# Placement of the extra-form tiles and timing of the deferred norm-2 work and the DRAM weight sums in the gated feed-forward loop

A Trainium2 kernel in Tile, reviewed for correctness before it was run.

## The reference

~~~python
import math
import jax, jax.numpy as jnp
from jax import lax
import numpy as np
D_MODEL = 1024
BATCH = 1
SEQ = 256
DEPTH = 1
MEM_LEN = 256
POOL_WIDTH = D_MODEL // 2
POOL_WINDOWS = (2, 4, 8, 16)
POOL_GROUP = POOL_WIDTH // len(POOL_WINDOWS)
ATTN_WIDTH = D_MODEL - POOL_WIDTH
ATTN_HEAD_DIM = 64
ATTN_HEADS = ATTN_WIDTH // ATTN_HEAD_DIM
IN_WIDTH = POOL_WIDTH + 3 * ATTN_WIDTH
MOBA_BLOCK = 256
MOBA_TOPK = 3
Q_CHUNK = 16
XATTN_HEADS = 4
XATTN_HEAD_DIM = D_MODEL // XATTN_HEADS
D_FF = -(-8 * D_MODEL // (3 * 256)) * 256
DEEPNORM_ALPHA = (2.0 * DEPTH) ** 0.25
DEEPNORM_BETA = (8.0 * DEPTH) ** -0.25
LN_EPS = 1e-5
kernel_name = "hymba_pool_moba_deepnorm_layer"
def layer_norm(x, g, b):
    xf = x.astype(jnp.float32)
    mu = jnp.mean(xf, axis=-1, keepdims=True)
    var = jnp.mean(jnp.square(xf - mu), axis=-1, keepdims=True)
    return ((xf - mu) * lax.rsqrt(var + LN_EPS) * g + b).astype(x.dtype)
def multiscale_pool(u, w_pool, pool_scale):
    B_, S_, _ = u.shape
    uf = u.astype(jnp.float32)
    cs = jnp.pad(jnp.cumsum(uf, axis=1), ((0, 0), (1, 0), (0, 0)))
    t = jnp.arange(S_)
    groups = []
    for g, w in enumerate(POOL_WINDOWS):
        sl = slice(g * POOL_GROUP, (g + 1) * POOL_GROUP)
        c_hi = cs[:, 1:, sl]
        c_lo = jnp.pad(cs[:, :S_ + 1 - w, sl], ((0, 0), (w - 1, 0), (0, 0)))
        count = jnp.minimum(t + 1, w).astype(jnp.float32)[None, :, None]
        groups.append((c_hi - c_lo) / count - uf[..., sl])
    pooled = jnp.stack(groups, axis=2)
    mixed = jnp.einsum('bsgc,gcd->bsgd', pooled, w_pool.astype(jnp.float32))
    return (mixed.reshape(B_, S_, POOL_WIDTH) * pool_scale).astype(u.dtype)
def moba_attention(q, k, v):
    B_, S_, H, Dh = q.shape
    nb = -(-S_ // MOBA_BLOCK)
    s_pad = nb * MOBA_BLOCK
    pad = ((0, 0), (0, s_pad - S_), (0, 0), (0, 0))
    q, k, v = [jnp.pad(a, pad).transpose(0, 2, 1, 3) for a in (q, k, v)]
    kb = k.reshape(B_, H, nb, MOBA_BLOCK, Dh)
    vb = v.reshape(B_, H, nb, MOBA_BLOCK, Dh)
    k_mean = jnp.mean(kb.astype(jnp.float32), axis=3)
    topk = min(MOBA_TOPK, nb - 1)
    scale = ATTN_HEAD_DIM ** -0.5
    n_chunks = -(-S_ // Q_CHUNK)
    gather_blocks = jax.vmap(jax.vmap(lambda tab, ix: tab[ix]))
    def chunk_fn(ci):
        q0 = ci * Q_CHUNK
        blk = q0 // MOBA_BLOCK
        qc = lax.dynamic_slice_in_dim(q, q0, Q_CHUNK, axis=2)
        k_own = lax.dynamic_slice_in_dim(k, blk * MOBA_BLOCK, MOBA_BLOCK, axis=2)
        v_own = lax.dynamic_slice_in_dim(v, blk * MOBA_BLOCK, MOBA_BLOCK, axis=2)
        qpos = q0 + jnp.arange(Q_CHUNK)
        kpos = blk * MOBA_BLOCK + jnp.arange(MOBA_BLOCK)
        s_own = jnp.einsum('bhqd,bhkd->bhqk', qc, k_own,
                           preferred_element_type=jnp.float32) * scale
        s_own = jnp.where(kpos[None, :] <= qpos[:, None], s_own, -jnp.inf)
        if topk > 0:
            gate = jnp.einsum('bhqd,bhnd->bhqn', qc.astype(jnp.float32), k_mean)
            gate = jnp.where(jnp.arange(nb) < blk, gate, -jnp.inf)
            _, idx = lax.top_k(gate, topk)
            valid = idx < blk
            k_sel = gather_blocks(kb, idx)
            v_sel = gather_blocks(vb, idx)
            s_sel = jnp.einsum('bhqd,bhqnkd->bhqnk', qc, k_sel,
                               preferred_element_type=jnp.float32) * scale
            s_sel = jnp.where(valid[..., None], s_sel, -jnp.inf)
            s_sel = s_sel.reshape(B_, H, Q_CHUNK, topk * MOBA_BLOCK)
            p = jax.nn.softmax(jnp.concatenate([s_sel, s_own], axis=-1), axis=-1)
            p_sel = p[..., :topk * MOBA_BLOCK].reshape(B_, H, Q_CHUNK, topk, MOBA_BLOCK)
            p_own = p[..., topk * MOBA_BLOCK:]
            o = (jnp.einsum('bhqnk,bhqnkd->bhqd', p_sel.astype(v.dtype), v_sel,
                            preferred_element_type=jnp.float32)
                 + jnp.einsum('bhqk,bhkd->bhqd', p_own.astype(v.dtype), v_own,
                              preferred_element_type=jnp.float32))
        else:
            p_own = jax.nn.softmax(s_own, axis=-1)
            o = jnp.einsum('bhqk,bhkd->bhqd', p_own.astype(v.dtype), v_own,
                           preferred_element_type=jnp.float32)
        return o.astype(q.dtype)
    out = lax.map(chunk_fn, jnp.arange(n_chunks))
    out = out.transpose(1, 0, 3, 2, 4).reshape(B_, n_chunks * Q_CHUNK, H, Dh)
    return out[:, :S_]
def memory_cross_attention(h, mem, w_xq, w_xkv, w_xo):
    B_, S_, D = h.shape
    M = mem.shape[1]
    q = (h @ w_xq).reshape(B_, S_, XATTN_HEADS, XATTN_HEAD_DIM)
    kv = mem @ w_xkv
    k = kv[..., :D].reshape(B_, M, XATTN_HEADS, XATTN_HEAD_DIM)
    v = kv[..., D:].reshape(B_, M, XATTN_HEADS, XATTN_HEAD_DIM)
    s = jnp.einsum('bshd,bmhd->bhsm', q, k,
                   preferred_element_type=jnp.float32) * (XATTN_HEAD_DIM ** -0.5)
    p = jax.nn.softmax(s, axis=-1)
    o = jnp.einsum('bhsm,bmhd->bshd', p.astype(v.dtype), v).reshape(B_, S_, D)
    return o @ w_xo
def swiglu(h, w_gate, w_up, w_down):
    return (jax.nn.silu(h @ w_gate) * (h @ w_up)) @ w_down
def setup_inputs(seed: int = 0) -> dict:
    key = jax.random.key(seed)
    ks = jax.random.split(key, 20)
    f32 = jnp.float32
    nrm = lambda k, shape, s: jax.random.normal(k, shape, f32) * s
    L, D = DEPTH, D_MODEL
    return {
        "x": nrm(ks[0], (BATCH, SEQ, D), 1.0),
        "mem": nrm(ks[1], (BATCH, MEM_LEN, D), 1.0),
        "w_in": nrm(ks[2], (L, D, IN_WIDTH), D ** -0.5),
        "w_pool": nrm(ks[3], (L, len(POOL_WINDOWS), POOL_GROUP, POOL_GROUP), POOL_GROUP ** -0.5),
        "pool_scale": 1.0 + nrm(ks[4], (L, POOL_WIDTH), 0.02),
        "w_out": nrm(ks[5], (L, D, D), D ** -0.5 * DEEPNORM_BETA),
        "ln1_g": 1.0 + nrm(ks[6], (L, D), 0.02),
        "ln1_b": nrm(ks[7], (L, D), 0.02),
        "w_xq": nrm(ks[8], (L, D, D), D ** -0.5),
        "w_xkv": nrm(ks[9], (L, D, 2 * D), D ** -0.5),
        "w_xo": nrm(ks[10], (L, D, D), D ** -0.5 * DEEPNORM_BETA),
        "ln2_g": 1.0 + nrm(ks[11], (L, D), 0.02),
        "ln2_b": nrm(ks[12], (L, D), 0.02),
        "w_gate": nrm(ks[13], (L, D, D_FF), D ** -0.5),
        "w_up": nrm(ks[14], (L, D, D_FF), D ** -0.5),
        "w_down": nrm(ks[15], (L, D_FF, D), D_FF ** -0.5 * DEEPNORM_BETA),
        "ln3_g": 1.0 + nrm(ks[16], (L, D), 0.02),
        "ln3_b": nrm(ks[17], (L, D), 0.02),
    }
def reference(x, mem, w_in, w_pool, pool_scale, w_out, ln1_g, ln1_b, w_xq, w_xkv, w_xo,
              ln2_g, ln2_b, w_gate, w_up, w_down, ln3_g, ln3_b):
    B_, S_, _ = x.shape
    h = x
    for l in range(DEPTH):
        z = h @ w_in[l]
        u = z[..., :POOL_WIDTH]
        q = z[..., POOL_WIDTH:POOL_WIDTH + ATTN_WIDTH].reshape(B_, S_, ATTN_HEADS, ATTN_HEAD_DIM)
        k = z[..., POOL_WIDTH + ATTN_WIDTH:POOL_WIDTH + 2 * ATTN_WIDTH].reshape(B_, S_, ATTN_HEADS, ATTN_HEAD_DIM)
        v = z[..., POOL_WIDTH + 2 * ATTN_WIDTH:].reshape(B_, S_, ATTN_HEADS, ATTN_HEAD_DIM)
        pool_out = multiscale_pool(u, w_pool[l], pool_scale[l])
        attn_out = moba_attention(q, k, v).reshape(B_, S_, ATTN_WIDTH)
        mix = jnp.concatenate([pool_out, attn_out], axis=-1) @ w_out[l]
        h = layer_norm(DEEPNORM_ALPHA * h + mix, ln1_g[l], ln1_b[l])
        h = layer_norm(DEEPNORM_ALPHA * h + memory_cross_attention(h, mem, w_xq[l], w_xkv[l], w_xo[l]),
                       ln2_g[l], ln2_b[l])
        h = layer_norm(DEEPNORM_ALPHA * h + swiglu(h, w_gate[l], w_up[l], w_down[l]),
                       ln3_g[l], ln3_b[l])
    return h
_drawn_inputs = setup_inputs
def setup_inputs(seed=0):
    import zlib
    import numpy as np
    out = dict(_drawn_inputs(seed))
    spreads = {}
    factors = {'pool_scale': 8.0,
     'ln1_b': 2.761,
     'ln2_g': 2.728,
     'ln2_b': 2.769,
     'ln3_g': 2.861,
     'ln3_b': 2.874}
    for name, (base, spread) in spreads.items():
        noise = np.random.default_rng([zlib.crc32(name.encode()), seed]).standard_normal(out[name].shape)
        drawn = base * np.exp(spread * noise) if base else spread * noise
        out[name] = __import__('jax').numpy.asarray(drawn.astype(out[name].dtype))
    for name, factor in factors.items():
        out[name] = (out[name] * factor).astype(out[name].dtype)
    return out
~~~

## The kernel before

This version passed the check below.

Parts that the change does not touch are left out, as marked.

~~~python
from contextlib import ExitStack
import concourse.bass as bass
import concourse.tile as tile
from concourse import mybir
from concourse.masks import make_identity
from concourse._compat import with_exitstack
F32 = mybir.dt.float32
F32R = mybir.dt.float32r
AF = mybir.ActivationFunctionType
OP = mybir.AluOpType
AX = mybir.AxisListType
P = 128
D = 1024
S = 256
T = S // P
KD = D // P
CW = 256
HD = 64
XH = 4
DFF = 2816
FB = DFF // P
NFC = DFF // CW
WINDOWS = (2, 4, 8, 16)
PADW = 16
ALPHA = 2.0 ** 0.25
EPS = 1e-5
NEG = -3.0e38
RAW_BUFS, W_BUFS, LATE_BUFS = 7, 8, 1
A8_BUFS = 11
PR_BUFS = 6
BUSY = 7
MIXED = (2, 0)
CROSSED = (0, 1)
SINGLE = (2, 3, 6, 7)
DOWN = (1, 2, 3, 4, 5, 6, 7, 8, 10, 0, 9)
SUMMED = DOWN[:-2]
LAST = DOWN[-2:]
ROWS = (5, 6)
ALL = slice(None)
CUT = 640
def r32(t):
    return t.bitcast(F32)
class Stream:
    def __init__(self, nc, raw_pool, pool):
        self.nc, self.raw_pool, self.pool = nc, raw_pool, pool
        self.fourth, self.held_raw = {}, {}
        self.src, self.raws, self.tiles, self.homes = [], [], [], []
# ... lines 48 to 50 left out
        self.cuts, self.casts = {}, {}
        self.homes_of, self.slots = {"ring": pool}, [[-1, "ring"] for _ in range(W_BUFS)]
        self.ahead, self.unsplit, self.apart = W_BUFS, [], False
    def add(self, src, parts=2):
# ... lines 55 to 68 left out
    def fetch(self, upto, queue):
        while len(self.raws) < min(upto, len(self.src)):
# ... lines 71 to 76 left out
            else:
                raw = self.raw_pool.tile(self.shape(i), F32, tag="raw", name=f"w{i}r")
# ... lines 79 to 84 left out
    def shape(self, i):
        if i in self.fourth:
            i = self.fourth[i]
        return list(self.src[i].shape)
    def widen(self, kind, pool):
        self.homes_of[kind] = pool
        self.slots.append([-1, kind])
        self.ahead += 1
# ... lines 93 to 105 left out
    def cast(self):
# ... lines 107 to 114 left out
        if kind in ("last", "acts"):
            _, n, width = shape = self.shape(i)
            both = self.homes_of[kind].tile([P, 2 * n, width], F32R, name=f"w{i}b", tag="a8")
            hi, lo = both[:, :n], both[:, n:]
        else:
            hi, lo = (self.homes_of[kind].tile(self.shape(i), F32R, name=f"w{i}{part}", **tag)
# ... lines 121 to 133 left out
    def low(self):
        if self.unsplit:
            i, hi, lo, s = self.unsplit.pop(0)
            self.nc.vector.tensor_sub(lo[:, :, s], self.raws[i][:, :, s], r32(hi[:, :, s]))
            self.fetch_ahead()
    def prepare(self, upto):
# ... lines 140 to 171 left out
):
    nc = tc.nc
    cp = ctx.enter_context(tc.tile_pool(name="const", bufs=1))
    dram = ctx.enter_context(tc.tile_pool(name="dram", bufs=1, space=bass.MemoryType.DRAM))
    rp = ctx.enter_context(tc.tile_pool(name="raw", bufs=RAW_BUFS, side="right"))
    wp = ctx.enter_context(tc.tile_pool(name="weights", bufs=W_BUFS))
    ap = ctx.enter_context(tc.tile_pool(name="acts", bufs=A8_BUFS))
    sp = ctx.enter_context(tc.tile_pool(name="small", bufs=3))
    pa = ctx.enter_context(tc.tile_pool(name="pacc", bufs=4, space=bass.MemoryType.PSUM))
    pb = ctx.enter_context(tc.tile_pool(name="pmisc", bufs=4, space=bass.MemoryType.PSUM))
    ctx.enter_context(tc.manual_schedule())
    early = ctx.enter_context(ExitStack())
    ep = early.enter_context(tc.tile_pool(name="early", bufs=1))
    def a8(name, dt=F32):
        return ap.tile([P, KD, S], dt, tag="a8", name=name)
    def bank(name):
        return pb.tile([P, 512], F32, tag="b", name=name)
    def accbank(name):
        return pa.tile([P, 512], F32, tag="acc", name=name)
# ... lines 191 to 198 left out
    c_qk = []
    for k in range(KD):
        if k < 3:
            first = [ws.add(block(w_qkv, (2 * k + j) * P * 512, (1, 512)), 1)[0] for j in range(2)]
            c_qk.append(range(first[0], first[1] + 1))
        else:
            c_qk.append(ws.add(block(w_qkv, k * P * 1024, (2, 512)), 1))
    c_v = [ws.add(block(w_qkv, (KD + i) * P * 1024, (2, 512)), 1) for i in range(KD // 2)]
    ws.cuts[0] = [(slice(0, 256), nc.scalar), (slice(256, 512), nc.scalar)]
    ws.casts[0] = [[slice(0, 128), slice(128, 256)], [slice(256, 512)]]
    c_u = [cols(w_u, c) for c in range(2)]
    c_xk = [cols(w_xk, c) for c in range(4)]
    mix_z = dram.tile([P, 2, len(MIXED), 512], F32, name="mix_z")
    mix_w = dram.tile([P, len(MIXED), 512], F32, name="mix_w")
# ... lines 213 to 219 left out
    c_one = [rows(w_out, k, 0) for k in SINGLE]
    c_xv = [rows(w_xkv, k, D) for k in range(KD)]
    c_xq = [cols(w_xq, c) for c in range(4)]
    xo_z = dram.tile([P, 2, len(CROSSED), 512], F32, name="xo_z")
    xo_w = dram.tile([P, len(CROSSED), 512], F32, name="xo_w")
# ... lines 225 to 232 left out
    c_xo[1]["o"] = c_xo[0]["o"]
    c_xone = [rows(w_xo, k, 0) for k in range(2 * len(CROSSED), KD)]
    gs_z = dram.tile([P, 2, KD // 2, 512], F32, name="gs_z")
    gs_w = dram.tile([P, KD // 2, 512], F32, name="gs_w")
    c_gu, c_gs = {}, [{} for _ in range(KD // 2)]
    for c in range(NFC):
        if c not in ROWS:
            c_gu[c] = ws.add(w_gu[c], 4)
        elif c == ROWS[0]:
            for j in range(KD // 2):
                c_gs[j]["y"] = ws.add(w_gs[:, 0:2, j, :], 1)[0]
                if j % 2 == 0:
# ... lines 245 to 247 left out
    sum_z = dram.tile([P, 2, len(SUMMED), 512], F32, name="sum_z")
    sum_w = dram.tile([P, len(SUMMED), 512], F32, name="sum_w")
    c_dn = {}
    for j, c in enumerate(SUMMED):
        add = {"y": lambda: ws.add(w_sum[:, 0:2, j, :], 1)[0],
               "o": lambda: ws.add(w_sum[:, 3, j:min(j + 2, len(SUMMED)), :], 1)[0],
# ... lines 254 to 261 left out
    xt = ap.tile([P, T, D], F32, tag="a8", name="xt")
    class Both:
        def __init__(self, name):
            self.tiles = [ap.tile([P, KD // 2, 2, S], F32R, tag="a8", name=f"{name}{i}") for i in range(2)]
# ... lines 266 to 274 left out
    def load_x():
        for t in range(T):
            nc.sync.dma_start(xt[:, t, :], x[t * P:(t + 1) * P, :])
    xr = a8("xr")
    home = [ap.tile([P, 4, 512], F32, tag="a8", name=f"wr{i}") for i in range(2)]
    ws.homes = [home[0][:, n:n + 1, :] for n in range(4)]
# ... lines 281 to 286 left out
    def load_mem():
        mr.append(a8("mr"))
        nc.sync.dma_start(mr[0], mem_t)
    def split_mem(k):
        split(*mT.parts(k, 4), mr[0][:, k:k + 4, :])
    pool_w = ep.tile([P, 4 * P + 4], F32, name="pool_w")
# ... lines 293 to 296 left out
    def load_norm(tag, i, v):
        def load():
            if i not in gbs:
                gbs[i] = ap.tile([P, 2, D], F32, tag="a8", name=f"gb{i}")
# ... lines 301 to 311 left out
    def load_first():
        gbs[1] = ap.tile([P, 2, D], F32, tag="a8", name="gb1")
# ... lines 314 to 319 left out
    turned = cp.tile([P, 2, KD], F32, name="turned")
# ... lines 321 to 329 left out
    THIRD = len(SUMMED) // 3
# ... lines 331 to 333 left out
    def begin_second(i):
        js = slice(i * THIRD, (i + 1) * THIRD)
        nc.sync.dma_start(sum_w[:, js], w_sum[:, 1, js])
    for i, c in enumerate((1, 2, 8)):
        ws.before(c_gu[c][0], lambda i=i: begin_sums(i))
        ws.before(c_gu[c][2], lambda i=i: begin_second(i))
    def add_to(dst, src):
        nc.gpsimd.dma_start(dst, src, accum_op=OP.add, max_dma_last_dim=8192)
    def add_quarters(i):
        js = slice(i * THIRD, (i + 1) * THIRD)
        add_to(sum_z[:, :, js], w_sum[:, 2:4, js])
        add_to(sum_w[:, js], sum_z[:, 1, js])
    ident = cp.tile([P, P], F32, name="ident")
    nc.vector.memset(ident, 0.0)
    make_identity(nc, ident, nomemset=True)
    ident_r = cp.tile([P, P], F32R, name="ident_r")
    nc.vector.tensor_copy(ident_r, ident)
    tri = ep.tile([P, S], F32, name="tri")
    nc.vector.memset(tri, 0.0)
    nc.gpsimd.affine_select(
        out=tri[:, P:], in_=tri[:, P:], compare_op=OP.is_ge, fill=NEG, base=0,
        pattern=[[-1, P]], channel_multiplier=1,
    )
    cnt = ep.tile([P, PADW], F32, name="cnt")
    nc.gpsimd.iota(cnt, pattern=[[1, PADW]], base=1, channel_multiplier=0,
                   allow_small_or_imprecise_dtypes=True)
    mhalf = cp.tile([P, 96], F32, name="mhalf")[:, 0:1]
    nc.vector.memset(mhalf, -0.5)
    upad = ep.tile([P, 4, PADW + S], F32, name="upad")
    nc.vector.memset(upad[:, :, :PADW], 0.0)
    fac = ep.tile([P, 4, PADW], F32, name="fac")
# ... lines 365 to 369 left out
    def pair(hl, *ix):
        return hl[0][ix], hl[1][ix]
    def proj_both(pss, numbers, yT, group=KD):
        for k0 in range(0, KD, group):
            for k in range(k0, k0 + group):
                hi, _ = ws.get(numbers, k)
                for b, ps in enumerate(pss):
                    nc.tensor.matmul(ps, hi[:, b * P:(b + 1) * P], yT.both(k), start=k == 0, stop=False,
                                     skip_group_check=True)
                yield
            for k in range(k0, k0 + group):
                _, lo = ws.parts_of(numbers, k)
                for b, ps in enumerate(pss):
                    nc.tensor.matmul(ps[:, S:], lo[:, b * P:(b + 1) * P], yT.pair(k)[0], start=False,
                                     stop=k == KD - 1, skip_group_check=True)
                ws.done(numbers, k)
                if ws.pace == 1:
                    ws.next()
                yield
    def proj_n(pss, numbers, yT, last=True):
        for k in range(KD):
            for t, ps in pss.items():
                three(ps, yT.pair(k, slice(t * P, (t + 1) * P)), ws.get(numbers, k), k == 0, k == KD - 1)
            if last:
                ws.done(numbers, k)
# ... lines 395 to 420 left out
    def split(h, l, ps):
        nc.scalar.copy(h, ps)
        nc.vector.tensor_sub(l, ps, r32(h))
    def split_scaled(h, l, ps, scale):
        nc.scalar.mul(h, ps, scale)
        nc.vector.scalar_tensor_tensor(l, ps, scale, r32(h), op0=OP.mult, op1=OP.subtract)
    def transpose_tok(dst, tok, t, k0, copy=None):
        ps = bank("tp")
# ... lines 429 to 435 left out
    def transpose_unit(dst, tok, t, k0, y):
# ... lines 437 to 445 left out
        yield
        nc.vector.tensor_sub(lo, y, r32(hi))
    qkT = a8("qkT")
    qT, kT = qkT[:, 0:4, :], qkT[:, 4:8, :]
    def keep_busy(n):
# ... lines 451 to 463 left out
    def product_qk(k):
        x_hi, x_lo = xT.pair(k)
        first, last = k == 0, k == KD - 1
        def part(i):
            hl = ws.parts_of(c_qk[k], i // 4)
# ... lines 469 to 501 left out
    keep_busy(BUSY)
    for k in range(2, KD, 2):
        ws.before_split(c_qk[k][0], lambda k=k: split_xt(k))
    load_xt(0, 1)
# ... lines 506 to 512 left out
    load_xt(6)
    for g, w in enumerate(WINDOWS):
        nc.vector.tensor_scalar(fac[:, g, :], cnt, float(w), 1.0 / w, op0=OP.min, op1=OP.mult)
    nc.vector.reciprocal(fac, fac)
    x0_hi, x0_lo = xT.pair(0)
    nc.vector.tensor_copy(x0_hi, xr[:, 0, :])
    nc.vector.tensor_sub(x0_lo, xr[:, 0, :], r32(x0_hi))
    ws.prepare(2)
    split_xt(1, 1)
    ws.held = False
    for k in range(KD):
        ws.held = k >= 6
        product_qk(k)
    ws.held = False
    def exps(dst, src, mx, sign=1.0):
        sm = sp.tile([P, 2], F32, name="sm", bufs=6)
        for j in range(2):
            nc.scalar.activation(dst[:, j, :], src[:, j, :], AF.Exp, bias=mx[:, j:j + 1], scale=sign,
                                 accum_out=sm[:, j:j + 1])
        return sm
    def scaled(dst, sm):
        nc.vector.reciprocal(sm, sm)
        for j in range(2):
            nc.vector.tensor_scalar(dst[:, j, :], dst[:, j, :], sm[:, j:j + 1], None, op0=OP.mult)
    def negmax(src):
        mx = sp.tile([P, 2], F32, name="mx", bufs=6)
# ... lines 539 to 541 left out
    def scores(hq, t):
# ... lines 543 to 551 left out
        for j in range(2):
            pr = sp.tile([P, 2, S], F32, name="pr", bufs=PR_BUFS)[:, :, :w]
            mx = sp.tile([P, 2], F32, name="mx", bufs=6)
# ... lines 555 to 558 left out
            probs[hq, t, j] = pr
        for pr, sm in todo:
            scaled(pr, sm)
    cT = ap.tile([P, 2, 4, S], F32R, tag="a8", name="cT")
    forms = ap.tile([P, len(MIXED), 8, P], F32, tag="a8", name="forms")
# ... lines 564 to 573 left out
    def mix_forms(i):
        t = ap.tile([P, 2, 8, P], F32R, tag="a8", name=f"mix{i}")
        mixed[i] = t[:, 0], t[:, 1]
        split(*mixed[i], forms[:, i])
    def probs_t(hp):
# ... lines 579 to 585 left out
        sb = sp.tile([P, 2, 512], F32, name="sb", tag="pair", bufs=3)
# ... lines 587 to 590 left out
    vt = sp.tile([P, T, 512], F32, name="vt", tag="pair", bufs=3)
# ... lines 592 to 605 left out
    def windows(c):
        cur, n = upad[:, 2 * c:2 * c + 2, :], 1
        for j, g in enumerate((2 * c, 2 * c + 1)):
            while n < WINDOWS[g]:
                nxt = ep.tile([P, 2, PADW + S], F32, name="win", bufs=4)
                nc.gpsimd.tensor_add(nxt[:, j:, 2 * n - 1:], cur[:, j:, 2 * n - 1:], cur[:, j:, n - 1:PADW + S - n])
                cur, n = nxt, 2 * n
            sums[g] = cur[:, j, :]
            nc.gpsimd.tensor_mul(sums[g][:, PADW:2 * PADW], sums[g][:, PADW:2 * PADW], fac[:, g, :])
    def pool_diff(g):
        pl = upad[:, g, PADW:]
        nc.vector.scalar_tensor_tensor(pl, sums[g][:, PADW:], 1.0 / WINDOWS[g], pl, op0=OP.mult, op1=OP.subtract)
    def mix_pool(g):
# ... lines 619 to 622 left out
        if lo is not None:
            nc.vector.scalar_tensor_tensor(lo, pm[:, :S], psc[:, g:g + 1], r32(hi),
                                           op0=OP.mult, op1=OP.subtract)
    def do_v():
# ... lines 627 to 631 left out
    def do_u():
        for c in range(2):
            pss = [accbank("pu") for _ in range(2)]
            yield from proj_both(pss, c_u[c], xT)
            for f, ps in enumerate(pss):
                y = upad[:, 2 * c + f, PADW:]
                nc.scalar.copy(y, ps[:, S:])
                nc.vector.tensor_add(y, ps[:, :S], y)
            windows(c)
            if c == 0:
                add_to(mix_w, mix_z[:, 1])
    xkT = (a8("xkTh", F32R), a8("xkTl", F32R))
    def split_both(hi, lo, left, pss):
        for f, ps in enumerate(pss):
            nc.scalar.copy(hi[:, f], ps[:, :S])
        for f, ps in enumerate(pss):
            nc.vector.tensor_sub(left[:, f], ps[:, :S], r32(hi[:, f]))
        for f, ps in enumerate(pss):
            nc.vector.tensor_add(lo[:, f], ps[:, S:], left[:, f])
    def do_xk():
        for c in range(4):
            pss = [accbank("pxk") for _ in range(2)]
            yield from proj_both(pss, c_xk[c], mT, KD if c else 4)
            left = sp.tile([P, 2, S], F32, name="xkl", tag="pr", bufs=PR_BUFS)
            split_both(*[y[:, 2 * c:2 * c + 2, :] for y in xkT], left, pss)
# ... lines 657 to 686 left out
    mix_pool(1)
    add_forms(forms, nc.gpsimd)
    pool_diff(2)
    run(xk, 8)
# ... lines 691 to 703 left out
    late = ctx.enter_context(tc.tile_pool(name="late", bufs=LATE_BUFS))
    rows_of = {}
    class Norm:
        def __init__(self, i, t, tok, dst=None):
            self.i, self.tok = i, tok
            if i not in rows_of:
                rows_of[i] = ap.tile([P, T, D], F32, tag="a8", name=f"r{i}")
            self.r = rows_of[i][:, t, :]
            self.dst = self.r if dst is None else dst
            self.st = sp.tile([P, 4, 6], F32, name="st")
# ... lines 714 to 726 left out
        def stats(self):
            self.mv = sp.tile([P, 2], F32, name="mv")
            nc.vector.bn_aggr(self.mv, self.st[:, :self.n, :])
            self.rs = sp.tile([P, 1], F32, name="rs")
            nc.gpsimd.tensor_tensor(self.rs, self.mv[:, 1:2], mhalf, op=OP.pow)
        def centre(self, c0, c1, src=None):
            s = slice(c0, c1)
# ... lines 734 to 743 left out
        def add_bias(self, c0, c1):
            s = slice(c0, c1)
            nc.gpsimd.tensor_add(self.dst[:, s], self.dst[:, s], gb["b", self.i][:, s])
        def unit(self):
            for c0, c1 in HALVES:
# ... lines 749 to 764 left out
    HALVES = ((0, 512), (512, D))
    PIECES = tuple((t, *half) for t in range(T) for half in HALVES)
# ... lines 767 to 770 left out
    h1 = ap.tile([P, T, D], F32, tag="a8", name="h1")
    PLAN = {"y": ((0, 2, 2), (1, 3, 7)), "z": ((1, 5, 5), (0, 7, 4)), "w": ((0, 4, 3), (1, 6, 6))}
# ... lines 773 to 788 left out
    class Shared:
        def __init__(self, norms, m):
            self.norms, self.m = norms, m
            self.sums = [sp.tile([P, 512], F32, name=name, tag="pr", bufs=PR_BUFS) for name in ("m1", "u2", "u3")]
# ... lines 793 to 829 left out
    shared = Shared(norms, mm)
    for t, norm in enumerate(norms):
        shared.combine(t)
        for half in HALVES:
# ... lines 834 to 850 left out
    xv = [ap.tile([P, T, D], F32R, tag="a8", name=f"xv{i}") for i in range(2)]
# ... lines 852 to 867 left out
    def do_xq(h):
        pss = [(bank if h == 0 else accbank)("pxq") for _ in range(2)]
        yield from proj_both(pss, c_xq[h], h1T)
        xqT[h] = hi, lo = [sp.tile([P, 2, S], F32R, name=f"xq{i}", tag="pr", bufs=PR_BUFS) for i in range(2)]
        left = sp.tile([P, 2, S], F32, name="xql", tag="pr", bufs=PR_BUFS)
        for f, ps in enumerate(pss):
            nc.scalar.mul(hi[:, f], ps[:, :S], 256 ** -0.5)
            nc.vector.scalar_tensor_tensor(left[:, f], ps[:, :S], 256 ** -0.5, r32(hi[:, f]),
                                           op0=OP.mult, op1=OP.subtract)
            nc.vector.scalar_tensor_tensor(lo[:, f], ps[:, S:], 256 ** -0.5, left[:, f],
                                           op0=OP.mult, op1=OP.add)
    def xscores(h, home=None):
# ... lines 880 to 882 left out
        order += [(t, kk, q_lo, xkT[0]) for t in range(T) for kk in range(2)]
        for n, (t, kk, q, k) in enumerate(order):
            nc.tensor.matmul(ps[:, t, :], q[:, kk, t * P:(t + 1) * P], k[:, 2 * h + kk], start=n == 0,
                             stop=q is q_lo and kk == 1, skip_group_check=True)
        pr = sp.tile([P, 2, S], F32, name="xpr", tag="pr", bufs=PR_BUFS)
        xpr[h] = pr, exps(pr, ps, negmax(ps))
    def xscaled(h):
        pr, sm = xpr[h]
        scaled(pr, sm)
        xpr[h] = pr
    def xprobs_t(h, home=None):
# ... lines 894 to 897 left out
        st = sp.tile([P, 2, 2, S], F32R, name="xst", tag="pair", bufs=3)
        xpt[h] = st[:, 0], st[:, 1]
        split(*xpt[h], pp)
    def xattend(h, home=None):
# ... lines 902 to 906 left out
        if h in CROSSED:
            q = sp.tile([P, 8, P], F32, name="xforms", tag="pair", bufs=3)
            nc.scalar.copy(q[:, 0:4].rearrange("p (d t) s -> p d (t s)", d=2), po)
            add_forms(q)
            t = ap.tile([P, 2, 8, P], F32R, tag="a8", name=f"cross{h}")
# ... lines 912 to 914 left out
        if not others:
            others.append(ap.tile([P, 2, 4, S], F32R, tag="a8", name="others"))
        j = 2 * (h - len(CROSSED))
        split(others[0][:, 0, j:j + 2, :], others[0][:, 1, j:j + 2, :], po)
    ws.widen("late", late)
    ws.widen("last", late)
    ws.widen("acts", ap)
    ws.widen("acts", ap)
    xq = [do_xq(h) for h in range(XH)]
    run(xq[0], 3)
# ... lines 925 to 977 left out
    h2T = Both("h2T")
    h2f = a8("h2f")
    h2 = ap.tile([P, T, D], F32, tag="a8", name="r2")
    rows_of[2] = h2
# ... lines 982 to 1010 left out
    warm = sp.tile([P, 40], F32, name="warm", bufs=1)[:, 0:1]
# ... lines 1012 to 1051 left out
    ws.apart = False
    gT, shared = {}, []
    def gated_parts(c):
        if c in SUMMED:
            t = (late if c == 8 else ap).tile([P, 2, 8, P], F32R, tag="a8", name=f"g{c}")
            gT[c] = t[:, 0], t[:, 1]
            return
        if not shared:
            shared.append(ap.tile([P, 2, 8, P], F32R, tag="a8", name="go"))
        j = LAST.index(c)
        gT[c] = tuple(shared[0][:, n, 4 * j:4 * j + 4] for n in range(2))
    def gated_pair(c, k, t):
        return pair(gT[c], ALL, 2 * k + t)
    sg0 = sp.tile([P, T, CW], F32, name="sg", tag="pr", bufs=PR_BUFS)
    def gated_row(t, ps):
# ... lines 1067 to 1069 left out
    def gated_t():
# ... lines 1071 to 1074 left out
        gated_parts(0)
        split(gT[0][0], gT[0][1], pt.rearrange("p f (t s) -> p (f t) s", t=T))
    class Gated:
        def __init__(self, c, pss):
            self.c, self.pss = c, pss
            self.forms = sp.tile([P, 8, P], F32, name="sq", tag="pair", bufs=3)
            gate = self.forms[:, 0:4].rearrange("p (f t) s -> p f (t s)", f=2)
            self.sums = [gate, sp.tile([P, 2, S], F32, name="sg", tag="pr", bufs=PR_BUFS)]
        def add(self):
            for i, y in enumerate(self.sums):
                for f in range(2):
                    ps = self.pss[2 * i + f]
                    nc.scalar.copy(y[:, f, :], ps[:, S:])
                    nc.vector.tensor_add(y[:, f, :], ps[:, :S], y[:, f, :])
        def multiply(self):
            gate, up = self.sums
            nc.scalar.activation(gate, gate, AF.Silu, bias=0.0, scale=1.0)
            nc.vector.tensor_mul(gate, gate, up)
        def split(self):
            gated_parts(self.c)
            hi, lo = gT[self.c]
            q, n = self.forms, 4
            if self.c in SUMMED:
# ... lines 1098 to 1100 left out
    def make_forms():
        q = h2f.rearrange("p (j f) (t s) -> p j f t s", f=2, t=2)
        at = {(f, t): q[:, :, f, t] for f in range(2) for t in range(2)}
        nc.vector.tensor_sub(at[1, 1], at[0, 1], at[1, 1])
        yield
        nc.vector.tensor_sub(at[0, 1], at[0, 0], at[0, 1])
        yield
        nc.vector.tensor_sub(at[0, 0], at[1, 1], at[0, 0])
        yield
        nc.vector.tensor_add(at[1, 0], at[1, 0], at[0, 0])
        yield
        for j in (0, 4):
            hi, lo = (y[:, j:j + 4] for y in extra)
            nc.scalar.copy(hi, h2f[:, j:j + 4])
            yield
            nc.vector.tensor_sub(lo, h2f[:, j:j + 4], r32(hi))
            yield
    FORM_AT = {6: (0, 0), 4: (0, 1), 7: (1, 0), 5: (1, 1)}
    def row_form(j, form):
        if form < 4:
            return h2T.pair(2 * j + form // 2, slice(form % 2 * P, (form % 2 + 1) * P))
        f, t = FORM_AT[form]
        return pair(extra, ALL, 2 * j + f, slice(t * P, (t + 1) * P))
    class Rows:
        def __init__(self):
            self.m = {n: accbank(f"g{n}") for n in (1, 2, 6, 7)}
            self.begun = set()
        def products(self):
            at = {"y": ((0, 2, 2), (1, 3, 7)), "z": ((0, 7, 4), (1, 5, 5)), "w": ((1, 6, 6), (0, 4, 3))}
            lasts = len(c_gs) - 1
            for j, numbers in enumerate(c_gs):
                if j in (0, lasts):
                    order = [("o", 0, 0), ("o", 1, 0)] * (j == 0) + [(w, 0, i) for i in range(2) for w in
                                                                    ("ywz" if j == 0 else "wzy")]
                else:
                    order = [(w, 0, i) for w in ("yowz" if j % 2 == 0 else "ywz") for i in range(2)]
                    order = [(w, i, 0) if w == "o" else (w, 0, i) for w, _, i in order]
                n_done = 0
                for what, i, k in order:
                    half, n, form = (i, 1, 0) if what == "o" else at[what][k]
                    number = numbers[what]
                    ws.prepare(number + 1)
                    hi, lo = ws.tiles[number]
                    if n not in self.m:
                        self.m[n] = bank(f"g{n}")
                    three(self.m[n], row_form(j + i if what == "o" else j, form), (hi[:, half], lo[:, half]),
                          n not in self.begun, True, True)
                    self.begun.add(n)
                    n_done += 1
                    if j not in (0, lasts) and n_done % 2 == 0:
                        ws.used += 1
                    if n_done == len(order) and j in (0, lasts):
                        ws.used += len(numbers)
                    if j == lasts:
                        self.leave(n)
                    ws.next()
                    yield
                if j == lasts - 1:
                    self.leave(1)
        def leave(self, n):
            m = self.m[n]
            if n == 1:
                self.sums = [sp.tile([P, 512], F32, name=f"row{i}", tag="pr", bufs=PR_BUFS) for i in range(4)]
                self.rows = ((self.sums[0], self.sums[1]), (self.sums[3], self.sums[2]))
            gate, up, u3, gate1 = self.sums
            if n == 1:
                nc.scalar.copy(gate, m)
            if n == 6:
                nc.vector.tensor_add(up, m, gate)
            if n == 7:
                nc.vector.tensor_add(u3, m, up)
            if n == 2:
                nc.vector.tensor_add(gate, m, gate)
                nc.scalar.activation(gate, gate, AF.Silu, bias=0.0, scale=1.0)
            if n == 4:
                nc.vector.tensor_add(gate1, m, u3)
                nc.scalar.activation(gate1, gate1, AF.Silu, bias=0.0, scale=1.0)
            if n == 5:
                nc.vector.tensor_sub(u3, m, u3)
                nc.vector.tensor_sub(up, m, up)
            if n == 3:
                nc.vector.tensor_add(up, m, up)
        def multiply(self):
            for gate, up in self.rows:
                nc.vector.tensor_mul(gate, gate, up)
        def transposed(self):
            self.pt = []
            for i in range(len(ROWS)):
                pt = bank("pgt").rearrange("p (f t s) -> p f t s", f=2, t=T)
                for f in range(2):
                    for t in range(T):
                        c = (2 * i + f) * P
                        nc.tensor.transpose(pt[:, f, t], self.rows[t][0][:, c:c + P], ident)
                self.pt.append(pt)
        def split(self):
            for c, pt in zip(ROWS, self.pt):
                q = sp.tile([P, 8, P], F32, name="sq", tag="pair", bufs=3)
                nc.scalar.copy(q[:, 0:4].rearrange("p (f t) s -> p f t s", f=2), pt)
                gated_parts(c)
                add_forms(q)
                split(*gT[c], q)
    first = [bank("pg") for t in range(T)]
    gu0 = proj_n({0: first[0]}, c_gu[0], h2T, False)
    run(gu0, 7)
    transpose_tok(h2T, h2[:, 1, :], 1, 0, h2f)
    run(gu0)
    ws.narrow("last")
    ws.narrow("acts")
    ws.ahead -= 1
    ws.ahead -= 1
    gated_row(0, first[0])
    transpose_tok(h2T, h2[:, 1, :], 1, 4, h2f)
    ws.held = False
    run(proj_n({1: first[1]}, c_gu[0], h2T))
    gated_row(1, first[1])
    left, rows, later = None, None, norms[0].vectors()
    extra = [a8(f"extra{i}", F32R) for i in range(2)]
    more_forms = make_forms()
    for c in range(1, NFC):
        if c == ROWS[0]:
            run(more_forms)
            rows = Rows()
            gu = rows.products()
            run(gu, 3)
            left.multiply()
            run(gu, 3)
            left.split()
            run(gu, 16)
            ws.held = True
            run(gu)
            ws.held = False
            left = rows
        if c in ROWS:
            continue
        pss = [(accbank if c % 2 else bank)("pg") for _ in range(4)]
        if c == 3:
            ws.ahead += 1
            ws.widen("spare", sp)
            for i in range(2):
                add_quarters(i)
        if c == 7:
            add_quarters(2)
        gu = proj_both(pss, c_gu[c], h2T, KD if c < NFC - 3 else 4)
        run(gu, 2)
        if left:
            left.multiply()
        run(gu, 2)
        if c < ROWS[0]:
            run(more_forms, 2)
        if left and left is rows:
            run(gu, 3)
            left.transposed()
            left.split()
        elif left:
            left.split()
            run(later, 2)
        else:
            run(gu, 4)
            gated_t()
        if c >= 2:
            run(gu, 7)
            ws.held = True
        run(gu)
        left = Gated(c, pss)
        left.add()
        ws.held = False
    ws.next()
    def store(t, y, c0, c1, queue=nc.sync):
        queue.dma_start(out[t * P:(t + 1) * P, c0:c1], y[:, c0:c1])
    m = {n: accbank(f"m{n}") for n in (1, 2, 3, 5)}
    m |= {n: bank(f"m{n}") for n in (7, 6, 4, 0)}
    begun = set()
    def into(n, y, w, cols=ALL, ps=None):
        three((m[n] if ps is None else ps)[:, cols], y, w, n not in begun, True, True)
        begun.add(n)
    def summed(c):
        nxt = SUMMED[min(SUMMED.index(c) + 1, len(SUMMED) - 1)]
        plan = {"y": ((0, c, 2, 2), (1, c, 3, 7)), "z": ((1, c, 5, 5), (0, c, 7, 4)),
                "w": ((0, c, 4, 3), (1, c, 6, 6)), "o": ((0, c, 1, 0), (1, nxt, 1, 0))}
        order = c_dn[c]
        if c == SUMMED[-1]:
            plan["o"], order = plan["o"][:1], "ozwy"
        for what in order:
            number = c_dn[c][what]
            ws.prepare(number + 1)
            for half, of, n, form in plan[what]:
                into(n, pair(gT[of], ALL, form), tuple(a[:, half] for a in ws.tiles[number]))
                ws.next()
                yield
            ws.used += 1
            ws.next()
    QUARTERS = {2: (0, 0, 512), 3: (0, 512, D), 4: (1, 0, 512), 0: (1, 512, D)}
    def pieces():
        for group in (((2, 0, 512),), ((3, 0, 512),), ((4, 0, 512),), ((0, 0, 256),), ((0, 256, 512),)):
            n, c0, c1 = group[0]
            ps = accbank("acc")[:, :c1 - c0] if c0 else None
            for part in rest if c0 else ():
                nc.tensor.matmul(ps, ident_r, part, start=part is rest[0], stop=False, skip_group_check=True)
            for c in LAST:
                for k, number in enumerate(c_dn[c]):
                    ws.prepare(number + 1)
                    for n, c0, c1 in group:
                        t, first, _ = QUARTERS[n]
                        w = pair(ws.tiles[number], ALL, 0, slice(first + c0, first + c1))
                        if ps is None:
                            into(n, gated_pair(c, k, t), w, slice(c0, c1))
                        else:
                            three(ps, gated_pair(c, k, t), w, False, True, True)
                    yield
            for n, *_ in group:
                yield m[n] if ps is None else ps
    def down():
        for c in SUMMED:
            yield from summed(c)
    dn = down()
    run(dn, 2)
    left.multiply()
    run(dn, 1)
    left.split()
    run(dn)
    norms = [Norm(3, t, h2[:, t, :]) for t in range(T)]
    Shared(norms, m).combine(0, 1)
    rest = [sp.tile([P, CW], F32R, name=f"rest{i}", tag="pr", bufs=PR_BUFS) for i in range(2)]
    nc.scalar.copy(rest[0], norms[1].r[:, 768:])
    dn = pieces()
    norm = norms[0]
    for half in HALVES:
        add(norm, *half, until(dn))
        norm.measure(*half)
    nc.vector.tensor_sub(rest[1], norms[1].r[:, 768:], r32(rest[0]))
    norm.stats()
    for half in HALVES:
        norm.centre(*half)
    for half in HALVES:
        norm.scale_rows(*half)
        norm.add_bias(*half)
    store(0, norm.r, 0, D)
    norm = norms[1]
    add(norm, *HALVES[0], until(dn))
    norm.measure(*HALVES[0])
    add(norm, 512, 768, until(dn)[:, :256])
    norm.measure(512, 768)
    acc = until(dn)
    norm.measure(768, D, acc)
    norm.stats()
    norm.centre(768, D, acc)
    norm.centre(CUT, 768)
    norm.centre(0, CUT)
    diag = sp.tile([P, P], F32, name="diag", tag="pr", bufs=PR_BUFS)
    nc.scalar.activation(diag, ident, AF.Copy, bias=0.0, scale=norm.rs)
    ps = bank("end")[:, :D - CUT]
    nc.tensor.matmul(ps, ident, gb["b", 3][:, CUT:], start=True, stop=False)
    nc.tensor.matmul(ps, diag, norm.r[:, CUT:], start=False, stop=True)
    norm.scale(0, 512)
    store(1, norm.r, 0, 512)
    nc.scalar.copy(norm.r[:, CUT:], ps)
    store(1, norm.r, CUT, D, nc.scalar)
    norm.scale(512, CUT)
    store(1, norm.r, 512, CUT)
    run(dn)
_INS = ["x", "x_t", "mem_t", "w_qkv", "w_u", "w_pool", "w_out", "w_mix", "ln1", "w_xq", "w_xk",
        "w_xkv", "w_xo", "w_xs", "ln2_g", "ln2_b", "ln2_t", "w_gu", "w_gs", "w_down", "w_sum", "ln3_g", "ln3_b"]
def kernel(**inputs):
    import numpy as np
    import concourse.bacc as bacc
    from concourse.bass_utils import run_bass_kernel_spmd
    nc = bacc.Bacc("TRN2", target_bir_lowering=False, num_devices=1, dynamic_dma_scratch_size=1024)
    arrays, args = {}, []
    given = {name: np.asarray(a).reshape(np.shape(a)[1:]) for name, a in inputs.items()}
    def transposed(a):
        return a.reshape(S, KD, P).transpose(2, 1, 0)
    def chunks(w):
        return w.reshape(KD, P, -1, CW).transpose(2, 1, 0, 3)
    given["w_pool"] = np.concatenate([given["w_pool"].transpose(1, 0, 2).reshape(P, 4 * P),
                                      given["pool_scale"].reshape(4, P).T], axis=1)
    def blocks(a, groups):
        a = a.reshape(-1, P, a.shape[1])
        return np.concatenate([a[g].transpose(1, 0, 2).ravel() for g in groups])
    w_in, pairs = given["w_in"], [[k, k + 1] for k in range(0, KD, 2)]
    given["ln1"] = np.stack([given["ln1_g"], given["ln1_b"]])
    given["x_t"] = blocks(given["x"].T, [[0], [1]] + pairs[1:])
    given["mem_t"] = transposed(given["mem"])
    given["ln2_t"] = np.stack([given["ln2_g"], given["ln2_b"]]).reshape(2, KD, P).transpose(2, 0, 1)
    first = w_in[:3 * P, 512:1536].reshape(3, P, 2, 512).transpose(0, 2, 1, 3)
    given["w_qkv"] = np.concatenate([first.ravel(), w_in[3 * P:, 512:1536].ravel(), blocks(w_in[:, 1536:], pairs)])
# ... lines 1386 to 1392 left out
    given["w_xs"] = quarters(given["w_xo"], CROSSED)
    cs = slice(ROWS[0] * CW, (ROWS[-1] + 1) * CW)
    both = np.concatenate([given["w_gate"][:, cs], given["w_up"][:, cs]], axis=1)
    given["w_gs"] = quarters(both, range(KD // 2))
    for name in _INS:
        a = np.ascontiguousarray(given[name])
        arrays[f"in_{name}"] = a
        args.append(nc.dram_tensor(f"in_{name}", a.shape, mybir.dt.from_np(a.dtype), kind="ExternalInput").ap())
    args.append(nc.dram_tensor("out_0", (S, D), F32, kind="ExternalOutput").ap())
# ... lines 1402 to 1406 left out
~~~

## The change

The change reschedules side work around the row-wise gated chunks. One of the two `extra` tiles moves into the `late` pool, whose single "a8" slot is idle between its last weight and `g8`. The second third of the down-projection weight sums is held back behind a small GpSimd copy that waits for chunk 4's low part, so its accumulating DMAs compete less with earlier weight loads. The remaining row-vector work of norm 2 is done in one go after the row chunks have been split, instead of two steps per chunk.

~~~diff
--- before.py
+++ after.py
@@ -1213,9 +1213,9 @@
     ws.held = False
     run(proj_n({1: first[1]}, c_gu[0], h2T))
     gated_row(1, first[1])
     left, rows, later = None, None, norms[0].vectors()
-    extra = [a8(f"extra{i}", F32R) for i in range(2)]
+    extra = [pool.tile([P, KD, S], F32R, tag="a8", name=f"extra{i}") for i, pool in enumerate((late, ap))]
     more_forms = make_forms()
     for c in range(1, NFC):
         if c == ROWS[0]:
             run(more_forms)
@@ -1224,8 +1224,11 @@
             run(gu, 3)
             left.multiply()
             run(gu, 3)
             left.split()
+            gate = sp.tile([P, 2], F32, name="sm", bufs=6)
+            nc.gpsimd.tensor_copy(gate, r32(gT[ROWS[0] - 1][1][:, 0, 0:2]))
+            add_quarters(1)
             run(gu, 16)
             ws.held = True
             run(gu)
             ws.held = False
@@ -1235,10 +1238,9 @@
         pss = [(accbank if c % 2 else bank)("pg") for _ in range(4)]
         if c == 3:
             ws.ahead += 1
             ws.widen("spare", sp)
-            for i in range(2):
-                add_quarters(i)
+            add_quarters(0)
         if c == 7:
             add_quarters(2)
         gu = proj_both(pss, c_gu[c], h2T, KD if c < NFC - 3 else 4)
         run(gu, 2)
@@ -1250,11 +1252,11 @@
         if left and left is rows:
             run(gu, 3)
             left.transposed()
             left.split()
+            run(later)
         elif left:
             left.split()
-            run(later, 2)
         else:
             run(gu, 4)
             gated_t()
         if c >= 2:
~~~

## The check

The check is the build for the chip, then a run in the instruction-level simulator with its race detector on. The run must end, and the outputs must be finite and agree with the reference within bounds. The ways it can end:

A. it passes
B. a data race: two accesses to the same memory (SBUF, PSUM or DRAM) that nothing orders, a PSUM bank conflict among them
C. a semaphore race: a wait that different increments can meet, or an increment or clear that is not ordered with a wait and can change what the wait sees
D. deadlock or hang: instructions wait on each other for ever, whether the build finds the cycle, the simulator stops, or the run times out
E. NaN or inf turns up in an output or on the way
F. wrong values: finite, but they differ from the reference by more than the check allows
G. a read of memory that was never written or still holds another tile's data, or an access out of bounds
H. the build refuses the kernel: no space, an operand or instruction that the hardware rules do not allow, or a check of the builder such as low-precision accumulation
I. the chip stops the program with an error

## The review, before the run

**Slot of `late`, tag "a8" (`LATE_BUFS` = 1).** It is the riskiest point, since a single slot now serves three owners in turn: a "last" weight, `extra0`, then `g8`.
- `ws.narrow("last")` stops new weights before the loop. The stream had 8 + 4 = 12 slots, and `proj_n(..., False)` keeps chunk 0's four weights unreleased. The last slot's weight is therefore at most the twelfth from `c_gu[0]`, which is the end of `c_gu[2]`.
- `extra0` is first written at the fifth step of `make_forms`. With `run(more_forms, 2)` from c = 1 that step falls in c = 3, after every matmul of chunk 2.
- `extra0` is last read in `rows.products()` at c = 5. `g8` is first written by `left.split()` in the c = 9 trip.
- No release comes after the write that needs it. Sizes agree: [P, 8, 256] and [P, 2, 8, 128] are both 8 KiB per partition.

**Slots of `ap`, tag "a8" (11).** The norm-2 vectors `gb2` (the likely operand of `later`) now live until c = 7, so the count is redone.
- At `g4` (c = 5): h2T 2, h2 1, gb2 1, extra1 1, go 1, g1–g4 4, total 10. `h2f` is finished, because eight steps of `make_forms` end at c = 4 before `g3` is written.
- At `g5` and `g6` (c = 7): extra1 is gone. h2T 2, h2 1, gb2 1, go 1, g1–g6 6, total 11. This fits exactly, and it must, because `left.split()` stands before `run(later)`.
- At `g7` (c = 8): gb2 is gone, and 2 + 1 + 1 + 7 = 11.
- The earlier version also reached 11 at `g7`. So `gb3` and the "acts" weights cannot be resident there, or it would not have built. The same fact closes `gb3` off at `g6`, since it stays live once loaded; new "acts" weights are stopped before the loop by `ws.narrow("acts")`.

**`later`.** The branch `left and left is rows` is reached at c = 7, since `left = rows` is set at c = 5 and c = 6 is skipped. `run(later)` then exhausts the generator. The final `h2` rows are next needed by `Norm(3, t, h2[:, t, :])`, well after. The transposes from `h2` precede the loop, so no reader sees a changed value.

**The `gate` copy.** `gT[4][1]` exists, because `left` is `Gated(4)` and its `split()` has just run. The slice `[:, 0, 0:2]` is [P, 2], matching `gate`. Both operands are in SBUF, as GpSimd needs. Tag "sm" already has this shape with six buffers, and its earlier tiles are dead. GpSimd waits only on an earlier VectorE write, so no cycle forms. `gate` is never read, which is harmless.

**`add_quarters(1)`.** `begin_sums(1)` and `begin_second(1)` hang on `c_gu[2][0]` and `c_gu[2][2]`, both fetched before c = 5, so the base copies precede the accumulates. Readers of `sum_z` and `sum_w` rows 3–5 are down-projection weights. About 14 row weights and 16 gate/up weights, plus the first down-projection thirds, lie between. The read-ahead of roughly 10 prepared plus 7 raw does not reach them. The two accumulates stay in order through the `sum_z` dependency. Thirds 0 and 2 touch disjoint slices, and each third is still added once.

**PSUM, semaphores, numerics.** No bank allocation changes, Tile generates all waits, and no arithmetic is reordered within a sum. The detector should see only tracked accesses.

**Least trust:** the exact fit of 11 `ap` slots at `g6`, because the bodies of `vectors` and the `gb3` load are not shown. One more live tile there would be a slot deadlock at build. The earlier version's own full count at `g7` argues against it.

Chances: A 89%, B 2%, C 1%, D 4%, E 0.5%, F 1%, G 1%, H 1%, I 0.5%.

Forecast: A.

## The result

The version passed the check. It also gave the right result on a Trainium2 chip.

## An earlier try

An earlier version of this change deadlocked:

~~~text
DeadlockException: Deadlock detected!
Tile w120r_3048 (needed by I-3049, InstDMACopy from kernel.py::80) is waiting for a slot of tag 'raw' of pool 'raw' (bufs=7); all of that tag's slots are held by w113r_2864, w114r_2874, w115r_2886, w116r_2952, w117r_2966, w118r_2980, w119r_3008.
Tile g7_3028 (needed by I-3032, InstTensorCopy from kernel.py::422) is waiting for a slot of tag 'a8' of pool 'acts' (bufs=11); all of that tag's slots are held by g1_2339, g2_2457, g3_2579, g4_2693, g5_2920, g6_2928, gb2_1251, go_2246, h2T0_1827, h2T1_1828, r2_1830.
Tile pg_3217 (needed by I-3226, InstMatmult from kernel.py::377) is waiting for a slot of tag 'b' of pool 'pmisc' (bufs=4); all of that tag's slots are held by pg_3000, pg_3001, pg_3002, pg_3003.
If the tiles on a line above must be live at the same time, raise bufs= for their tag or give some of them another tag.
  line 1406, in kernel: with tile.TileContext(nc) as tc:
~~~

From that version to this one:

~~~diff
--- before.py
+++ after.py
@@ -970,20 +970,19 @@
         hi, lo = ws.tiles[number]
         for half, n, form in at:
             three(xm[n], pair(crossed[j], ALL, form), (hi[:, half], lo[:, half]), j == 0, True, True)
     def other(k):
         return others[0][:, 0, k], others[0][:, 1, k]
     def first_rows(k, *pieces):
         return proj_rows({p: xm[2 + PIECES.index(p)] for p in pieces}, [c_xone[k]], lambda _: other(k), pieces,
                          False, True, False, True)
     h2T = Both("h2T")
-    h2r = a8("h2f", F32R)
-    h2f = r32(h2r)
+    h2f = a8("h2f")
     h2 = ap.tile([P, T, D], F32, tag="a8", name="r2")
     rows_of[2] = h2
     norms = [Norm(2, t, h1[:, t, :]) for t in range(T)]
     shared = Shared(norms, xm)
     products(0, "y", PLAN["y"])
     ws.used += 1
     products(0, "o", [(0, 1, 0)])
     xprobs_t(2, homes[0])
     ws.more()
@@ -1105,21 +1104,22 @@
         nc.vector.tensor_sub(at[1, 1], at[0, 1], at[1, 1])
         yield
         nc.vector.tensor_sub(at[0, 1], at[0, 0], at[0, 1])
         yield
         nc.vector.tensor_sub(at[0, 0], at[1, 1], at[0, 0])
         yield
         nc.vector.tensor_add(at[1, 0], at[1, 0], at[0, 0])
         yield
         for j in (0, 4):
-            nc.scalar.copy(extra[0][:, j:j + 4], h2f[:, j:j + 4])
+            hi, lo = (y[:, j:j + 4] for y in extra)
+            nc.scalar.copy(hi, h2f[:, j:j + 4])
             yield
-            nc.vector.tensor_sub(h2r[:, j:j + 4], h2f[:, j:j + 4], r32(extra[0][:, j:j + 4]))
+            nc.vector.tensor_sub(lo, h2f[:, j:j + 4], r32(hi))
             yield
     FORM_AT = {6: (0, 0), 4: (0, 1), 7: (1, 0), 5: (1, 1)}
     def row_form(j, form):
         if form < 4:
             return h2T.pair(2 * j + form // 2, slice(form % 2 * P, (form % 2 + 1) * P))
         f, t = FORM_AT[form]
         return pair(extra, ALL, 2 * j + f, slice(t * P, (t + 1) * P))
     class Rows:
         def __init__(self):
@@ -1208,19 +1208,19 @@
     ws.narrow("acts")
     ws.ahead -= 1
     ws.ahead -= 1
     gated_row(0, first[0])
     transpose_tok(h2T, h2[:, 1, :], 1, 4, h2f)
     ws.held = False
     run(proj_n({1: first[1]}, c_gu[0], h2T))
     gated_row(1, first[1])
     left, rows, later = None, None, norms[0].vectors()
-    extra = [a8("extra", F32R), h2r]
+    extra = [pool.tile([P, KD, S], F32R, tag="a8", name=f"extra{i}") for i, pool in enumerate((late, ap))]
     more_forms = make_forms()
     for c in range(1, NFC):
         if c == ROWS[0]:
             run(more_forms)
             rows = Rows()
             gu = rows.products()
             run(gu, 3)
             left.multiply()
             run(gu, 3)
@@ -1247,23 +1247,21 @@
         if left:
             left.multiply()
         run(gu, 2)
         if c < ROWS[0]:
             run(more_forms, 2)
         if left and left is rows:
             run(gu, 3)
             left.transposed()
             left.split()
-            run(later, 2)
+            run(later)
         elif left:
             left.split()
-            if c > ROWS[-1]:
-                run(later, 2)
         else:
             run(gu, 4)
             gated_t()
         if c >= 2:
             run(gu, 7)
             ws.held = True
         run(gu)
         left = Gated(c, pss)
         left.add()
~~~

## Which parts matter

Each of these was run through the same check:

- the change without its part at lines 1217 to 1217 (from `extra = [a8(f"extra{i}", F32R) for i in range(2)]`) of the kernel before: passed the check
- the change without its part at lines 1228 to 1228 (from `run(gu, 16)`) of the kernel before: gave wrong values ("output 0 (1, 256, 1024): relative error 3.472e-01 (under 2e-2 is asked for); farthest at (0, 69, 911): 3.3952181339263916 for -3.3877739906311035")
- the change without its part at lines 1239 to 1240 (from `for i in range(2):`) of the kernel before: gave wrong values ("output 0 (1, 256, 1024): relative error 5.169e-01 (under 2e-2 is asked for); farthest at (0, 8, 715): -5.398215293884277 for 2.3218204975128174")

## Why

**The eleven "a8" slots of `ap`.** This is the tightest place, and the earlier try decides it.
- Its message lists the holders when `g7` needs a slot: g1 to g6 (6), gb2, go, h2T0, h2T1 and r2, which is 11 of 11.
- `Gated(7)` is made at the end of trip c = 7, so its `left.split()` runs in trip c = 8 and first writes `g7` there. In the earlier try `run(later, 2)` followed that split. The writer of `g7` therefore came first in code order and needed gb2's slot, while steps of `later` still stood after it in the code. That those steps read gb2 is an inference, as the body of `vectors` is left out.
- The other two lines, for "raw" and "b", fit queues backed up behind that copy. This is a reading, not a run.
- This version calls `run(later)` at c = 7, in the branch `left and left is rows`, and so finishes the generator one trip before `g7`. The count at `g7` is then 2 + 1 + 1 + 7 = 11.
- `left.split()` at c = 7 still comes before `run(later)`, so g5 and g6 are written with gb2 live: 2 + 1 + 1 + 1 + 6 = 11. One more live tile there would be one too many (not run).

**The placement of `extra`.** `extra0` in `late` is not needed for the pass, since the run that keeps both tiles in `ap` also passed.
- With both there, `g4` (split in the c = 5 block) meets h2T 2, h2 1, gb2 1, extra 2, go 1 and g1–g4 4, which is 11. With the change it is 10.
- After `rows.products()` the extras are dead, so the counts at g5 to g7 do not depend on this.
- In `late`, `extra0` is last read at c = 5, and `g8` is first written at c = 9.

**`add_quarters(1)`.** It must happen exactly once.
- Without the added lines before `run(gu, 16)`, the second third is never completed, and the error was 3.472e-01.
- With the old loop `for i in range(2)` left at c = 3, the third is added at c = 3 and again at c = 5, and the error was 5.169e-01.
- The base copies come first in code order. The kernel before issued these accumulates at c = 3 and passed, so `begin_sums(1)` and `begin_second(1)` were already traced by then.
- Within a call, `add_to(sum_w[:, js], sum_z[:, 1, js])` reads what the first `add_to` writes, so Tile orders the two. The three thirds use disjoint `js`.
- The weights that read this third must be fetched after the add in code order. The right output shows that they are. The margin rests on fetch code that is left out.

**The `gate` copy.** It reads the low part of `g4`, which the `left.split()` just before it writes. The accumulates stand behind it on the GpSimd queue. Nothing reads `gate`, so it affects only timing. The version without the copy but with the add was not run.

**Not settled.** Changing `run(later)` alone was not run against this version. The margin by which the weight fetches trail the add is not shown, nor is whether the change is faster.

## On a chip

The version also gave the right result on a Trainium2 chip, so little about its values stays open. The DMA page of the Trainium skill says that an accumulating DMA reads its destination and writes it later with nothing holding the bytes in between, so the sums depend on Tile's waits between the base copies, the two accumulates and the weight fetches. Nothing shown says whether the later start of the second third helps the timing.

## The review in hindsight

The forecast was right. The step that decided it was the slot count trip by trip, above all "At `g7` (c = 8): gb2 is gone, and 2 + 1 + 1 + 7 = 11". The earlier try's holder list shows the same other occupants and gb2 still holding a slot, which fits the review's guess that gb2 is "the likely operand of `later`" without proving it. Its argument that `gb3` and the "acts" weights cannot be resident is borne out too: neither is in the list.

The review named two weakest places. It called the `late` slot "the riskiest point" and put least trust in the exact fit at `g6`. The one deadlock shown was over the slots of `ap`. Keeping both `extra` tiles in `ap` also passes, by count at 11 of 11 for `g4`, so the move to `late` frees one slot there but is not needed for the pass. It could have added that `run(later)` at c = 7 is what keeps the neighbouring `g7` from deadlocking.

On the sums it was right that each third is "still added once", and the two runs with a part left out show what either slip costs. Its case that the base copies come first rested on the hooks at `c_gu[2]`. A shorter argument was available: the kernel before issued the same accumulates at c = 3 and passed.

## What to carry to other kernels

When side work is moved to a later trip, recount the slots of its operands' tag at every first write between the old place and the new one. Where `tc.manual_schedule()` fixes the order, as here, check that work that holds the last slot is finished in code order before the first write of the tile that needs that slot. When an accumulating step is moved, check that the old call is gone and the new one is present, since here an add left out and an add done twice both gave finite, wrong values.
